# A change to a kernel

A Trainium2 kernel in raw Bass. Each change is traced through the code before it is run; then its result is given, and at the end why.

## The inputs

From the reference program:

~~~python
D_MODEL = 1024
BATCH = 1
SEQ = 1024
DEPTH = 1
CONV_WIDTH = D_MODEL
CONV_K = 3
N_Q_HEADS = 16
N_KV_HEADS = 4
HEAD_DIM = 64
ATTN_WIDTH = N_Q_HEADS * HEAD_DIM
KV_WIDTH = N_KV_HEADS * HEAD_DIM
WINDOW = 128
BLOCK = 128
N_BRANCHES = 2
EPS = 1e-6
NEG_INF = -1e30
IN_SIZES = (CONV_WIDTH, CONV_WIDTH, CONV_WIDTH, CONV_WIDTH,
            ATTN_WIDTH, KV_WIDTH, KV_WIDTH, ATTN_WIDTH,
            N_BRANCHES * D_MODEL)
IN_COLS = sum(IN_SIZES)
SPLIT_POINTS = tuple(int(c) for c in np.cumsum(IN_SIZES)[:-1])
N_MEM = 256
MIX_WIDTH = D_MODEL
POOL_WIDTH = MIX_WIDTH // 2
POOL_GROUPS = 4
POOL_GROUP_DIM = POOL_WIDTH // POOL_GROUPS
POOL_WINDOWS = (2, 4, 8, 16)
GLA_VALUE_WIDTH = MIX_WIDTH - POOL_WIDTH
GLA_KEY_WIDTH = GLA_VALUE_WIDTH // 2
GLA_HEADS = 4
GLA_DK = GLA_KEY_WIDTH // GLA_HEADS
GLA_DV = GLA_VALUE_WIDTH // GLA_HEADS
GLA_GATE_RANK = 16
GLA_GATE_NORMALIZER = 16.0
GLA_CHUNK = 64
OFF_Q = POOL_WIDTH
OFF_K = OFF_Q + GLA_KEY_WIDTH
XATTN_HEADS = 4
def setup_inputs(seed=0):
    out = dict(first_inputs(seed))
    for name, value in second_inputs(seed + 1).items():
        if name != "x":
            out[name + "_2"] = value
    return out
def setup_inputs(seed=0):
    import zlib
    import numpy as np
    out = dict(_drawn_inputs(seed))
    spreads = {}
    factors = {'q_norm_g': 8.0,
     'k_norm_g': 8.0,
     'sinks': 25.643,
     'gate_b': 8.0,
     'gk_b_2': 3.309,
     'gla_norm_w_2': 3.01,
     'norm_xattn_w_2': 8.0,
     'norm_mem_w_2': 7.201,
     'ffn_conv_b_2': 46.766,
     'norm_ffn_w_2': 8.0}
    for name, (base, spread) in spreads.items():
        noise = np.random.default_rng([zlib.crc32(name.encode()), seed]).standard_normal(out[name].shape)
        drawn = base * np.exp(spread * noise) if base else spread * noise
        out[name] = __import__('jax').numpy.asarray(drawn.astype(out[name].dtype))
    for name, factor in factors.items():
        out[name] = (out[name] * factor).astype(out[name].dtype)
    return out
~~~

## The kernel

This version passes the check below. Parts that the changes do not touch are left out, as marked.

~~~python
from contextlib import ExitStack
import concourse.bass as bass
from concourse import mybir
F32 = mybir.dt.float32
F32R = mybir.dt.float32r
U32 = mybir.dt.uint32
ALU = mybir.AluOpType
ACT = mybir.ActivationFunctionType
AX_X = mybir.AxisListType.X
P = 128
D = 1024
S = 1024
KT = D // P
HALF = 512
NB = S // P
EPS = 1e-6
NEG = -1e30
V_C, B_C, C_C, Z_C, Q_C, K_C, V_A, Z_A, G_A, G_B = 0, 8, 16, 24, 32, 40, 42, 44, 52, 60
HEADS, KV, DH = 16, 4, 64
MEM = 256
POOL_WINDOWS = (2, 4, 8, 16)
CHUNK = 64
XHEADS, XD = 4, 256
# ... lines 24 to 32 stand in the diff
T_WO = T_YA + 16
T_P = T_WO + 8
T_GL = T_P + 4
T_QK = T_GL + 1
T_V = T_QK + 4
T_R = T_V + 4
# ... lines 39 to 66 left out
class Tally:
    def __init__(self, eng, sem):
        self.eng, self.sem, self.base, self.n, self.i, self.per = eng, sem, 0, 0, None, 0
# ... lines 70 to 72 left out
    def add(self, ins):
        self.n += 1
        ins.then_inc(self.sem, 1)
    def link(self, ins):
        self.add(ins)
        self.eng.wait_ge(self.sem, self.value())
# ... lines 79 to 85 left out
def hybrid_then_mixer_kernel(nc, x, norm_g, w_in, conv_w, q_norm_g, k_norm_g, sinks, w_conv_out, w_attn_out,
# ... lines 87 to 91 left out
    with ctx:
        def sem(name):
            return ctx.enter_context(nc.semaphore(name))
        BIG = KT * S * 4
# ... lines 96 to 99 left out
        A, B, C, DD, E = (base0 + n * BIG for n in range(5))
        WRING = base0 + 5 * BIG
        def at(name, shape, dtype, offset):
            size = 4
            for n in shape[1:]:
                size *= n
            assert offset + size <= end0, (name, offset + size - end0)
            return nc.alloc_sbuf_tensor_at(name, shape, dtype, offset=offset)
# ... lines 108 to 112 left out
        def keep(name, shape, dtype):
            t = at(name, shape, dtype, top[0])
            size = 4
            for n in shape[1:]:
                size *= n
            top[0] += (size + 31) // 32 * 32
            return t
        R = keep("R", [P, S], F32)
        ident = keep("ident", [P, P], F32)
        ones = keep("ones", [P, P], F32)
        head_ones = keep("head_ones", [P, P], F32)
# ... lines 124 to 130 stand in the diff
        gcols = keep("gcols", [P, 2], F32)
        gkq = keep("gkq", [P, 1], F32)
        eps = keep("eps", [P, 1], F32)
        idle_act = keep("idle_act", [P, 8], F32)
        idle_dve = keep("idle_dve", [P, 8], F32)
        holds = [0]
        rq = keep("rq", [P, NB, 2, 4, 2], F32)
        small = keep("small", [P, 7, 2, 4], F32)
# ... lines 139 to 148 left out
        TMP = top[0]
# ... lines 150 to 152 left out
        vraw = at("vraw", [P, 2, S], F32, TMP)
# ... lines 154 to 157 left out
        cv = at("cv", [P, S + 2], F32, TMP + 4 * S)
        zt = at("zt", [P, S], F32, E + 24576)
        th = at("th", [P, S], F32, E + 28672)
        h1 = at("h1", [P, HALF], F32, TMP + 8 * S + 32)
        xhi = at("xhi", [P, KT, S], F32R, A)
        xlo = at("xlo", [P, KT, S], F32R, B)
        xraw = at("xraw", [P, NB, D], F32, C)
        xt32 = at("xt32", [P, KT, S], F32, E)
# ... lines 166 to 178 stand in the diff
        qhd = [at(f"q_hi_twice{n}", [P, 4 * P], F32R, E + 20480 + 2048 * n) for n in range(2)]
        qlo = [at(f"qlo{n}", [P, 4 * P], F32R, TMP + 8 * S + 32 + 2048 * n) for n in range(2)]
        ohi = at("ohi", [P, KT, S], F32R, DD)
        olo = at("olo", [P, KT, S], F32R, E)
        yc32 = at("yc32", [P, KT, S], F32, E)
# ... lines 184 to 242 left out
        HB = NB // 2
# ... lines 244 to 249 left out
        def ps(n):
            return bank[n // 2][:, n % 2, :]
# ... lines 252 to 259 left out
        s_acc = sem("acc_ready")
        s_free = sem("acc_free")
        s_pt = sem("params_transposed")
        s_pcol = sem("pcol_ready")
# ... lines 264 to 275 left out
        s_r = sem("r_ready")
        s_dve = sem("dve_order")
        s_ksq = sem("k_squares")
        s_kms = sem("k_mean_square")
        s_krs = sem("k_root")
        s_kn = sem("k_normed")
        s_khi = sem("k_hi")
# ... lines 283 to 290 stand in the diff
        s_phi = sem("unit_hi")
        s_plo = sem("unit_lo")
        s_vlo = sem("v_lo")
        s_s = sem("scores_ready")
# ... lines 295 to 378 left out
        s_gfin_loaded = sem("gfin_loaded")
        s_out_squared = sem("out_squared")
        s_out_normed = [sem(f"out_normed{n}") for n in range(2)]
        s_out_inverse = sem("out_inverse")
# ... lines 383 to 391 stand in the diff
        spill = nc.dram_tensor("x_spill", [P, KT * S], F32).ap()
        spill_v = spill.rearrange("p (k s) -> p k s", k=KT)
        conv_spill = nc.dram_tensor("conv_spill", [P, KT * S], F32).ap().rearrange("p (k s) -> p k s", k=KT)
        vo_spill = nc.dram_tensor("mem_v_out_spill", [P, KT * KT * P], F32).ap()\
            .rearrange("p (f k n) -> p f k n", f=KT, k=KT)
        block = ctx.enter_context(nc.Block())
        def cut(start, n):
            return slice(start, start + n) if isinstance(start, int) else bass.ds(start, n)
        def first_block(b):
            return isinstance(b, int)
# ... lines 402 to 409 left out
        def _(sp):
            def load(t, slot, src):
                if not isinstance(t, int) or t >= 2:
                    sp.wait_ge(s_wlo, t - 1)
                k = src.shape[1]
                sp.dma_start(wraw[slot][:, 0:k, :], src).then_inc(s_w[slot], 16)
            def loads(t0, n, *srcs):
                m = len(srcs)
                with sp.Fori(0, n // m) as i:
                    for j, (w, c, step) in enumerate(srcs):
                        load(m * i + (t0 + j), (t0 + j) % 2, w[:, :, bass.ds(i * step + c, 1), :]
                             .rearrange("p k t n -> p k (t n)"))
            x_v = x[0].rearrange("(b p) d -> p b d", p=P)
            def load_x(n):
                b, c = slice(n // 2 * 4, n // 2 * 4 + 4), slice(n % 2 * HALF, (n % 2 + 1) * HALF)
                sp.dma_start(xraw[:, b, c], x_v[:, b, c]).then_inc(s_x[n], 16)
            load(0, 0, w1[:, :, K_C, :])
            load_x(0)
            load_x(1)
            load(1, 1, w1[:, :, K_C + 1, :])
            load_x(2)
            load_x(3)
# ... lines 432 to 440 stand in the diff
            loads(T_YA, 16, (w1, G_A, 1), (tiles(w_conv_out[0]), 0, 1))
            wo = tiles(w_out[0])
            loads(T_WO, 8, (wo, 0, 2), (wo, 1, 2))
            win2 = w_in_2[0]
# ... lines 445 to 490 left out
        def _(pool):
            built = Tally(pool, s_const)
            built.link(pool.memset(ident[:, :], 0.0))
            built.link(pool.affine_select(out=ident[:, :], in_=ident[:, :], compare_op=ALU.not_equal, fill=1.0,
                                          base=0, pattern=[[-1, P]], channel_multiplier=1))
            built.link(pool.memset(eps[:, :], EPS))
            built.link(pool.memset(ones[:, :], 1.0))
            built.link(pool.memset(head_ones[:, :], 0.0))
            built.link(pool.memset(half_sel[:, :], 0.0))
# ... lines 500 to 505 stand in the diff
            built.link(pool.affine_select(out=mask_rest[:, :], in_=mask_rest[:, :], compare_op=ALU.is_ge, fill=NEG,
                                          base=P, pattern=[[-1, 2 * P]], channel_multiplier=1))
            built.link(pool.memset(mask_first[:, 0:P], NEG))
            built.link(pool.tensor_copy(mask_first[:, P:2 * P], mask_rest[:, P:2 * P]))
            assert built.n == CONSTS
# ... lines 511 to 519 left out
            for dst, src in late:
                pool.dma_start(dst, src).then_inc(s_par2, 16)
# ... lines 522 to 530 left out
            pool.wait_ge(s_sf, KV)
# ... lines 532 to 544 left out
            pool.wait_ge(s_acc, 2 * T_YA)
# ... lines 546 to 549 left out
            pool.wait_ge(s_acc, 2 * T_WO)
# ... lines 551 to 558 left out
            pool.wait_ge(s_acc, 2 * T_P)
# ... lines 560 to 563 left out
            pool.wait_ge(s_acc, 2 * T_XQ)
# ... lines 565 to 577 left out
            pool.wait_ge(s_acc, 2 * T_LAST)
# ... lines 579 to 581 left out
        def _(pe):
            def each(sem, base):
                return lambda k, h: None if h else (sem, base + k + 1)
            def dense(t, slot, hi, lo, k_tiles=KT, ready=None, banks=None):
                pe.wait_ge(s_wlo, t + 1)
                for h in range(2):
                    if banks is CONV_BANKS and h == 1:
                        pe.wait_ge(s_free, 2 * t)
                    elif not isinstance(t, int) or t >= 2:
                        pe.wait_ge(s_free, 2 * t + (h - 3))
                    acc = ps(2 * slot + h if banks is None else banks[slot][h])
                    for k in range(k_tiles):
                        if ready is not None and ready(k, h) is not None:
                            pe.wait_ge(*ready(k, h))
                        xh, xl = hi[:, k, h * HALF:(h + 1) * HALF], lo[:, k, h * HALF:(h + 1) * HALF]
                        pe.matmul(acc, whi[slot][:, k, :], xh, start=(k == 0), stop=False)
                        pe.matmul(acc, whi[slot][:, k, :], xl, start=False, stop=False)
                        last = pe.matmul(acc, wlo[slot][:, k, :], xh, start=False, stop=(k == k_tiles - 1))
                    last.then_inc(s_acc, 1)
# ... lines 601 to 605 left out
            pe.wait_ge(s_const, CONSTS)
            pe.wait_ge(s_par1, 16)
            pe.transpose(ps(7)[:, 0:KT], rows[0:KT, 0, :], ident[0:KT, 0:KT]).then_inc(s_pt, 1)
            def ring_bank(user):
                at_ = ring.index(user)
                if at_ == 3:
                    pe.wait_ge(s_pcol, 1)
                if at_ >= 4:
                    before = ring[at_ - 4]
                    if before == "r0":
                        pe.wait_ge(s_r, 1)
# ... lines 617 to 635 left out
            def key_step(t, n):
# ... lines 637 to 643 left out
                if k == KT - 1:
                    last.then_inc(s_acc, 1)
# ... lines 646 to 655 left out
            pe.wait_ge(s_r, 1)
            pe.wait_ge(s_par, 16 * (N_PAR - 1))
            pe.wait_ge(s_par2, 16 * N_PAR2)
            pe.transpose(ps(6)[:, 0:ROWS0], rows[0:ROWS0, 0, :], ident[0:ROWS0, 0:ROWS0])
            for n in range(2):
# ... lines 661 to 696 stand in the diff
                if u:
                    pe.wait_ge(s_sf, u)
                keys = slice(b * P, (b + 2) * P)
                for hh in range(4):
                    o = ps(4 + hh // 2)[:, (hh % 2) * 2 * P:(hh % 2 + 1) * 2 * P]
                    pe.matmul(o, qhd[u % 2][:, hh * P:(hh + 1) * P], kst[:, g, keys], start=True, stop=False)
                    last = pe.matmul(o, qlo[u % 2][:, hh * P:(hh + 1) * P], kst[:, g, keys], start=False, stop=True)
# ... lines 704 to 713 left out
            def weigh(u):
                b, g = u // 4, u % 4
                pe.wait_ge(s_ptlo, u + 1)
                if u:
                    pe.wait_ge(s_od, u)
                for kb in range(2):
                    pe.matmul(ps(3), vst[:, b + kb, g, :], pthi[:, kb, :], start=(kb == 0), stop=False)
# ... lines 721 to 731 stand in the diff
            weigh(last_u - 3)
            dense(T_Z, T_Z % 2, xhi, xlo, banks=CONV_BANKS)
            turn(last_u - 1)
            weigh(last_u - 2)
            pe.wait_ge(s_sf, last_u)
            dense(T_Z + 1, (T_Z + 1) % 2, xhi, xlo, banks=Z_BANKS)
            weigh(last_u - 1)
            dense(T_Z + 2, T_Z % 2, xhi, xlo)
# ... lines 740 to 751 left out
            with pe.Fori(0, 4) as i:
                for j in range(2):
                    dense(2 * i + (T_WO + j), (T_WO + j) % 2, mhi, mlo,
                          ready=lambda k, h: (s_mlo, k + h + 1) if h == 0 or k == KT - 1 else None)
# ... lines 756 to 761 left out
            for h in range(2):
# ... lines 763 to 768 left out
                last.then_inc(s_acc, 1)
            pe.wait_ge(s_pw_loaded, 16)
            for g in range(4):
                for h in range(2):
                    n = 2 * g + h
                    pe.wait_ge(s_p_windows, g + 1)
                    if n == 0:
                        pe.wait_ge(s_r, 4)
# ... lines 777 to 853 left out
            def part(t, h, acc, hi, lo, sem, value):
# ... lines 855 to 1001 left out
            for n in FF_GROUPS:
# ... lines 1003 to 1014 left out
                with pe.Fori(0, 4) as i:
                    for j in range(2):
                        dense(2 * i + (t + j), (t + j) % 2, fhi, flo, k_tiles=n,
                              ready=lambda k, h, n=n, done=done: (s_ffn_lo, 2 * (done - n + k) + h + 1))
# ... lines 1019 to 1029 left out
            def last_steps(n, k0, k1):
# ... lines 1031 to 1039 left out
                if k1 == FF_GROUPS[-1]:
                    last.then_inc(s_acc, 2)
# ... lines 1042 to 1059 left out
        def _(act):
            def split(t, slot):
                act.wait_ge(s_w[slot], 16 * (t // 2 + 1))
                if t >= 2:
                    act.wait_ge(s_acc, 2 * (t - 1))
                n, m = 4 if T_W2P <= t < T_XQ else KT, 16 if t == T_GL else P
                act.activation(whi[slot][:, 0:n, 0:m], wraw[slot][:, 0:n, 0:m], ACT.Copy).then_inc(s_whi, 1)
            def split_at(i, m, t0):
                slot = t0 % 2
                act.wait_ge(s_w[slot], i * (8 * m) + 16 * (t0 // 2 + 1))
                act.wait_ge(s_acc, i * (2 * m) + 2 * (t0 - 1))
                act.activation(whi[slot][:, :, :], wraw[slot][:, :, :], ACT.Copy).then_inc(s_whi, 1)
# ... lines 1072 to 1077 left out
            def par(dst, src):
                act.dma_start(dst, src).then_inc(s_par if n_par[0] else s_par1, 16)
# ... lines 1080 to 1093 left out
            act.activation(pcol[:, 0:KT], ps(7)[:, 0:KT], ACT.Copy).then_inc(s_pcol, 1)
            act.wait_ge(s_pcol, 1)
            def x_square(b):
# ... lines 1097 to 1100 left out
                act.activation(sq[0][:, :], xraw[:, b, :], ACT.Square, accum_out=xss[:, b:b + 1]).then_inc(s_sq, 1)
            for n in range(2 * KT):
# ... lines 1103 to 1115 left out
                if n == KT + 3 or n == 2 * KT - 1:
                    b = n - KT - 3
                    act.wait_ge(s_sq, b + 4)
                    act.activation(xroot[:, b:b + 4], xss[:, b:b + 4], ACT.Sqrt, bias=eps[:, 0:1],
                                   scale=1.0 / D).then_inc(s_rs, 1)
            act.wait_ge(s_acc, 3)
            split(2, 0)
            for t in range(2):
                act.wait_ge(s_free, 3 + t)
                act.activation(rk[t][:, :], kraw[:, t, :], ACT.Square).then_inc(s_ksq, 1)
            split(3, 1)
# ... lines 1127 to 1167 stand in the diff
                               ACT.Copy, scale=0.0)
            def unit_hi(b, g):
                if not first_block(b) or g >= 2:
                    hold(act, s_s, 4 * b + (g - 1))
                cur = cut(b * P, P)
# ... lines 1173 to 1183 left out
            def turned_hi(u):
# ... lines 1185 to 1187 left out
                act.activation(pthi[:, :, :], bank[3][:, :, :], ACT.Copy).then_inc(s_pthi, 1)
            def keep_o(u, b, g):
                q = 64 * (g % 2)
                cur = cut(b * P, P)
                act.activation(q32[q:q + 64, g // 2, :, cur],
                               ps(3)[64 - q:P - q, :].rearrange("p (h n) -> p h n", h=4), ACT.Copy).then_inc(s_oc, 1)
            def attend(b):
                for g in range(KV):
                    u = 4 * b + g
                    if first_block(b):
                        split(T_CONV + g + 1, (T_CONV + g + 1) % 2)
# ... lines 1199 to 1209 stand in the diff
            attend(0)
            with act.Fori(1, NB) as b:
                attend(b)
            last_u = 4 * NB
# ... lines 1214 to 1224 left out
            for i in range(2):
                for jj in range(4):
# ... lines 1227 to 1235 left out
                    act.activation(zth[:, :], zraw[:, :], ACT.Tanh, scale=0.5).then_inc(s_zt, 1)
                    hold(act, s_zof, i * 4 + (jj + 1))
                    act.activation(ohi[:, bass.ds(i * 4 + jj, 1), :].rearrange("p a n -> p (a n)"), zo[:, :],
                                   ACT.Copy).then_inc(s_zhi, 1)
            def gates(i, t0, g0, n0):
                for h in range(2):
                    hold(act, s_free, i * 4 + (2 * t0 + h + 1))
                    act.activation(tv[:, h * HALF:(h + 1) * HALF], tv[:, h * HALF:(h + 1) * HALF], ACT.Tanh,
                                   scale=0.5, bias=hgb[:, bass.ds(i + g0, 1)]).then_inc(s_gt, 1)
# ... lines 1245 to 1248 left out
            for h in range(2):
                half = slice(h * HALF, (h + 1) * HALF)
                for f in range(KT):
                    act.wait_ge(s_conv_back[4 * h + f // 2], 16)
                    act.activation(ohi[:, f, half], yc32[:, f, half], ACT.Copy).then_inc(s_chi, 1)
# ... lines 1254 to 1263 left out
            def merged_hi(f, n, cols):
                act.wait_ge(s_mg, n)
                act.activation(mhi[:, f, cols], merged[:, f, cols], ACT.Copy).then_inc(s_mhi, 1)
# ... lines 1267 to 1271 left out
            def residual(n, t0, hi, g):
                with act.Fori(0, 4) as i:
                    for j in range(2):
# ... lines 1275 to 1277 left out
                        act.activation(hi[:, bass.ds(f, 1), :], resid[:, bass.ds(f, 1), :], ACT.Copy,
                                       scale=pcol[:, bass.ds(f + g, 1)]).then_inc(s_xhi, 1)
                        hold(act, s_sum, f + (8 * n - 1))
                        act.activation(sq[j][:, :].rearrange("p (a n) -> p a n", a=1), resid[:, bass.ds(f, 1), :],
                                       ACT.Square).then_inc(s_sq, 1)
# ... lines 1283 to 1286 left out
            def log_gates(m):
                for h in range(2):
# ... lines 1289 to 1292 left out
                    act.activation(ghalf[:, :], ghalf[:, :], ACT.Ln, bias=ones[:, 0:1]).then_inc(s_gate_ln, 1)
            def gate_exps(m):
# ... lines 1295 to 1298 left out
                for h in range(2):
# ... lines 1300 to 1303 left out
                    act.activation(ghalf[:, :], gsum[:, half], ACT.Exp, scale=1.0 / 16).then_inc(s_gk_exp, 1)
                    act.wait_ge(s_gk_used, n + 1)
                    act.activation(ghalf[:, :], gsum[:, half], ACT.Exp, scale=-1.0 / 16)
                    act.activation(gk[:, m, half], gk[:, m, half], ACT.Exp, scale=1.0 / 16).then_inc(s_gk_exp, 1)
# ... lines 1308 to 1324 left out
            def gla_copy(b):
# ... lines 1326 to 1329 left out
                act.activation(gket[b % 2][:, :], ps(2)[:, 0:2 * P], ACT.Copy).then_inc(s_gla_copied, 1)
# ... lines 1331 to 1341 left out
            def gla_root(b):
# ... lines 1343 to 1345 left out
                act.activation(groot[:, :], bank[2][:, 0, 2 * P:2 * P + 4], ACT.Sqrt, bias=eps[:, 0:1],
                               scale=1.0 / P).then_inc(s_gla_o_root, 1)
# ... lines 1348 to 1422 left out
            for c in range(4):
                act.wait_ge(s_mem_turned, c + 1)
                for f in range(2 * c, 2 * c + 2):
                    last = act.activation(mthi[:, f, :], ps(4 + c)[:, (f % 2) * MEM:(f % 2 + 1) * MEM], ACT.Copy,
                                          scale=pcol[:, PCOL["norm_mem_w_2"] + f:PCOL["norm_mem_w_2"] + f + 1])
# ... lines 1428 to 1431 left out
            def x_exps(u):
# ... lines 1433 to 1436 left out
                for a in range(2):
                    b = 2 * j + a
                    last = act.activation(xsx[j % 2][:, a, :], ps(4 + j % 2)[:, a * MEM:(a + 1) * MEM], ACT.Exp,
                                          bias=nm[j % 2][:, a:a + 1], scale=xpos[:, b:b + 1],
# ... lines 1441 to 1479 left out
            def result_root(h):
                blocks = slice(HB * h, HB * h + HB)
# ... lines 1482 to 1484 left out
            def result_norm(b):
                act.wait_ge(s_out_inverse, b // HB + 1)
                act.activation(y[:, b, :], y[:, b, :], ACT.Copy, scale=oinv[:, b:b + 1]).then_inc(s_out_normed[1], 1)
            root(3)
            t, done = T_FF, 0
            for n in FF_GROUPS:
                with act.Fori(0, n) as i:
# ... lines 1492 to 1496 left out
                    for h in range(2):
# ... lines 1498 to 1500 left out
                        act.activation(fhi[:, bass.ds(i, 1), h * HALF:(h + 1) * HALF]
                                       .rearrange("p a n -> p (a n)"), yv[:, h * HALF:(h + 1) * HALF],
                                       ACT.Copy).then_inc(s_ffn_hi, 1)
# ... lines 1504 to 1527 left out
        def _(dve):
            order = Tally(dve, s_dve)
            def split(t, slot):
                dve.wait_ge(s_whi, t + 1)
                n = 4 if isinstance(t, int) and T_W2P <= t < T_XQ else KT
                if isinstance(t, int) and t == T_GL:
                    dve.tensor_tensor(whi[slot][:, :, 16:32], wraw[slot][:, :, 0:16],
                                      whi[slot][:, :, 0:16].bitcast(F32), ALU.subtract).then_inc(s_wlo, 1)
                    return
                dve.tensor_tensor(wlo[slot][:, 0:n, :], wraw[slot][:, 0:n, :], whi[slot][:, 0:n, :].bitcast(F32),
                                  ALU.subtract).then_inc(s_wlo, 1)
            def evac(t, h, slot, dst, parts=(0, P), bank_at=None):
                dve.wait_ge(s_acc, 2 * t + (h + 1))
                lo, hi = parts
                acc = ps(2 * slot + h if bank_at is None else bank_at)
                ins = dve.tensor_tensor(dst, acc[lo:hi, :], R[lo:hi, h * HALF:(h + 1) * HALF], ALU.mult)
                return ins
# ... lines 1545 to 1550 left out
            def inverse(n):
                for h in range(2):
                    dve.wait_ge(s_rs, 2 * n + h + 1)
                    dve.reciprocal(R[:, h * HALF:(h + 1) * HALF], ps(4 + h)).then_inc(s_r, 1)
                dve.wait_ge(s_r, 2 * n + 2)
# ... lines 1556 to 1567 left out
            def first_diag(h):
                dve.wait_ge(s_rs, h + 1)
                blocks = slice(4 * h, 4 * h + 4)
                order.link(dve.reciprocal(xinv[:, blocks], xroot[:, blocks]))
                dve.tensor_tensor(xdiag[:, h, :, :], ident[:, :].rearrange("p (a n) -> p a n", a=1)
                                  .broadcast_to([P, 4, P]), xinv[:, blocks].rearrange("p (b a) -> p b a", a=1)
                                  .broadcast_to([P, 4, P]), ALU.mult).then_inc(s_sum, 4)
            def first_r(h):
                dve.wait_ge(s_ms, h + 1)
                dve.tensor_copy(R[:, h * HALF:(h + 1) * HALF], ps(4 + ring.index(f"r{h}") % 4)).then_inc(s_r, 1)
                dve.wait_ge(s_r, h + 1)
            def keys(t, h):
                dve.wait_ge(s_acc, 2 * h + t + 1)
                half = slice(h * HALF, (h + 1) * HALF)
                dve.tensor_tensor(kraw[:, t, half], ps(2 * t + h), R[:, half], ALU.mult).then_inc(s_free, 1)
# ... lines 1583 to 1590 left out
            keys(0, 0)
            keys(1, 0)
            first_diag(1)
            dve.wait_ge(s_par2, 16 * N_PAR2)
            order.link(dve.tensor_tensor(gkq[:, :], gcols[:, 0:1], gcols[:, 1:2], ALU.mult))
            split(2, 0)
# ... lines 1597 to 1640 stand in the diff
                dve.wait_ge(s_phi, 4 * b + (g + 1))
                dve.tensor_tensor(qlo[g % 2][q:q + 64, :].rearrange("p (h n) -> p h n", h=4), q32[q:q + 64, g // 2, :, cur],
                                  qhd[g % 2][q:q + 64, :].bitcast(F32).rearrange("p (h n) -> p h n", h=4),
                                  ALU.subtract).then_inc(s_plo, 1)
            def sum_o(u, b, g):
# ... lines 1646 to 1684 left out
            def conv_part(b, g):
# ... lines 1686 to 1688 left out
                dst = (tv, zt, zt, zt)[g]
                for h in range(2):
                    evac(t, h, 0, dst[:, hs[h]], bank_at=CONV_BANKS[g % 2][h]).then_inc(s_free, 1)
                dve.wait_ge(s_free, 8 * b + (2 * (T_CONV + g) + 2))
# ... lines 1693 to 1708 left out
            def attend(b):
                for g in range(KV):
                    u = 4 * b + g
                    split(u + (T_CONV + 1), (g + 1) % 2)
                    unit_lo(b, g)
                    if not first_block(b) or g >= 1:
                        normalise(u - 1, (g - 1) % 2)
                    if not first_block(b) or g >= 2:
# ... lines 1717 to 1725 stand in the diff
            attend(0)
            with dve.Fori(1, NB) as b:
                order.enter(b, 18, 1)
                attend(b)
# ... lines 1730 to 1746 left out
            for i in range(2):
                for jj in range(4):
# ... lines 1749 to 1762 left out
                    dve.tensor_tensor(olo[:, fs, :].rearrange("p a n -> p (a n)"), zo[:, :],
                                      ohi[:, fs, :].rearrange("p a n -> p (a n)").bitcast(F32),
                                      ALU.subtract).then_inc(s_zlo, 1)
            def branch(t0, n0, last):
                def merge(i, h):
                    dve.wait_ge(s_gt, i * 2 + (n0 + h + 1))
                    dve.wait_ge(s_acc, i * 4 + (2 * t0 + 2 + h + 1))
# ... lines 1770 to 1780 left out
                def gate_evac(i):
                    for h in range(2):
                        evac(2 * i + t0, h, t0 % 2, tv[:, h * HALF:(h + 1) * HALF]).then_inc(s_free, 1)
                def conv_lo(h):
                    half = slice(h * HALF, (h + 1) * HALF)
                    for f in range(KT):
                        dve.wait_ge(s_chi, KT * h + f + 1)
                        dve.tensor_tensor(olo[:, f, half], yc32[:, f, half], ohi[:, f, half].bitcast(F32),
                                          ALU.subtract).then_inc(s_clo, 1)
# ... lines 1790 to 1823 left out
            def residual(n, t0, hi, lo, g):
                with dve.Fori(0, 4) as i:
                    for j in range(2):
# ... lines 1827 to 1830 left out
                        for h in range(2):
                            dve.wait_ge(s_acc, 2 * t + (h + 1))
# ... lines 1833 to 1837 left out
            dve.wait_ge(s_late, LATE_CONSTS)
            order.link(dve.memset(stats[:, :], 0.0))
            inverse(1)
            for g, w in enumerate(POOL_WINDOWS):
                t, slot = T_P + g, (T_P + g) % 2
                for h in range(2):
                    evac(t, h, slot, pool32[:, g, h * HALF:(h + 1) * HALF]).then_inc(s_free, 1)
# ... lines 1845 to 1847 left out
                while step < w:
                    dst = bufs[0][:, :]
# ... lines 1850 to 1912 left out
            for n in range(T_QK + 1, T_W2P - 1):
                dst = qk32[:, n - T_QK, :] if n < T_V else gv32[:, n - T_V, :] if n < T_R else r32[:, n - T_R, :]
# ... lines 1915 to 2169 left out
            def result_sum(h):
                blocks = slice(HB * h, HB * h + HB)
                dve.tensor_reduce(osum[:, blocks], osq[:, blocks, :], AX_X, ALU.add).then_inc(s_out_summed, 1)
            def result_inverse(h):
                blocks = slice(HB * h, HB * h + HB)
# ... lines 2175 to 2227 left out
~~~

## The check

Each version is built for the chip and then run in the instruction-level simulator with its race detector on. The run must end, and the outputs must be finite and agree with the reference within bounds. A version can fail by a data race, a semaphore race, a deadlock, NaN or inf, wrong values, a read of memory that it has not written, or a refusal by the build. The simulator fills memory that was never written with NaN and refuses most reads of bytes that still belong to an earlier tile.

## Change 1, to the kernel above

~~~diff
--- before.py
+++ after.py
@@ -24,9 +24,10 @@
 FF = 2816
 FF_TILES = FF // P
 FF_GROUPS = (8, 8, 6)
-T_KV = 0
-T_Q = T_KV + 4
-T_CONV = T_Q + 8
+Q_TILES = (2, 3, 4, 5, 6, 7, 10, 11)
+SUMS_BEHIND = (4, 4, 5, 6, 8, 9, 11, 12)
+V_TILES = (8, 9)
+T_CONV = 12
 T_Z = T_CONV + 32
 T_YB = T_Z + 8
 T_YA = T_YB + 16
@@ -124,7 +125,7 @@
         mask_rest = keep("mask_rest", [P, 2 * P], F32)
         late = top[0]
         mask_first = keep("mask_first", [P, 2 * P], F32)
-        half_sel = keep("half_sel", [P, 30], F32)
+        sel_r = keep("half_select", [P, 30], F32R)
         pcol = keep("pcol", [P, PCOLS], F32)
         hgb = keep("hgb", [P, 16], F32)
         sink = keep("sink", [P, HEADS], F32)
@@ -166,13 +167,17 @@
         xdiag = at("x_diag", [P, 2, 4, P], F32, TMP + 4 * S)
         xss, xroot, xinv = (at(name, [P, NB], F32, TMP + 13824 + 32 * n)
                             for n, name in enumerate(("x_square_sums", "x_root", "x_inverse")))
+        xinv2 = at("x_inverse_square", [P, NB], F32, TMP + 13824 + 96)
+        half_sel = at("half_sel", [P, 30], F32, TMP + 13824 + 128)
         q32 = at("q32", [P, 2, 4, S], F32, C)
-        sqq = at("sqq", [P, 2, 4, S], F32, E)
+        qsq = [at(f"q_squares{n}", [P, S], F32, E + 4096 + 4096 * n) for n in range(2)]
+        qsq_lo = [at(f"q_squares_lo{n}", [P, S], F32R, E + 4096 + 4096 * n) for n in range(2)]
+        qsq_hi = [at(f"q_squares_hi{n}", [P, S], F32R, E + 12288 + 4096 * n) for n in range(2)]
+        qsum = at("q_sums", [8, S], F32, E + 28672)
         kst = at("k_stacked", [P, KV, P + S], F32R, DD)
         vst = at("v_stacked", [P, NB + 1, KV, P], F32R, DD + 18432)
         kraw = at("kraw", [P, 2, S], F32, DD + 18432)
         rk = [at("rk0", [P, S], F32, DD + 26624), at("rk1", [P, S], F32, TMP + 8 * S)]
-        sq16 = at("sq16", [16, S], F32, TMP + 8 * S)
         Sx = [at(f"Sx{n}", [P, 4, 2 * P], F32, E + 4096 + 4096 * n) for n in range(2)]
         pthi = at("pthi", [P, 2, 4 * P], F32R, E + 12288)
         ptlo = at("ptlo", [P, 2, 4 * P], F32R, E + 16384)
@@ -283,8 +288,11 @@
         s_klo = sem("k_lo")
         s_qsq = sem("q_squares")
         s_qms = sem("q_mean_square")
-        s_q16 = sem("q_sums_copied")
-        s_q16t = sem("q_sums_turned")
+        s_qsq_hi = sem("q_squares_hi")
+        s_qsq_lo = sem("q_squares_lo")
+        s_qsum = sem("q_sums_copied")
+        s_qsum_t = sem("q_sums_turned")
+        s_qvar = sem("q_sums_scaled")
         s_qrs = sem("q_root")
         s_vt = sem("v_transposed")
         s_v = sem("v_ready")
@@ -383,9 +391,11 @@
         s_out_summed = sem("out_summed")
         s_out_root = sem("out_root")
         CONV_BANKS = ((0, 1), (2, 1))
+        V_BANKS = (4, 5, 4, 5)
+        SUM_BANKS = (4, 6)
         Z_BANKS = ((0, 1), (2, 4))
         ring = list(range(15)) + ["r0", 15, "r1"]
-        CONSTS, LATE_CONSTS = 15, 19
+        CONSTS, LATE_CONSTS = 16, 19
         def tiles(w):
             return w.rearrange("(k p) (t n) -> p k t n", p=P, n=P)
         w1 = tiles(w_in[0])
@@ -432,9 +442,9 @@
             for f in range(KT):
                 sp.wait_ge(s_xc, f + 5)
                 sp.dma_start(spill_v[:, f, :], xt32[:, f, :]).then_inc(s_spill, 16)
-            load(2, 0, w1[:, :, V_A, :])
-            load(3, 1, w1[:, :, V_A + 1, :])
-            loads(T_Q, 8, (w1, Q_C, 2), (w1, Q_C + 1, 2))
+            for t in range(2, T_CONV):
+                c = Q_C + Q_TILES.index(t) if t in Q_TILES else V_A + t - V_TILES[0]
+                load(t, t % 2, w1[:, :, c, :])
             loads(T_CONV, 32, (w1, V_C, 1), (w1, C_C, 1), (w1, B_C, 1), (w1, Z_C, 1))
             loads(T_Z, 8, (w1, Z_A, 2), (w1, Z_A + 1, 2))
             loads(T_YB, 16, (w1, G_B, 1), (tiles(w_attn_out[0]), 0, 1))
@@ -500,6 +510,7 @@
             for h in range(2):
                 built.link(pool.memset(head_ones[64 * h:64 * h + 64, 64 * h:64 * h + 64], 1.0))
                 built.link(pool.memset(half_sel[64 * h:64 * h + 64, 14 + h:15 + h], 1.0))
+            built.link(pool.tensor_copy(sel_r[:, :], half_sel[:, :]))
             built.link(pool.memset(mask_rest[:, :], 0.0))
             built.link(pool.affine_select(out=mask_rest[:, :], in_=mask_rest[:, :], compare_op=ALU.is_gt, fill=NEG,
                                           base=0, pattern=[[1, 2 * P]], channel_multiplier=-1))
@@ -661,36 +672,54 @@
                 m = 4 * FF_TILES
                 last = pe.transpose(ps(7)[:, n * m:(n + 1) * m], rows[0:m, 1 + n, :], ident[0:m, 0:m])
             last.then_inc(s_pt, 1)
-            dense(2, 0, xhi, xlo, ready=lambda k, h: (s_free, 3) if h and k == 0 else None)
-            dense(3, 1, xhi, xlo)
-            pe.wait_ge(s_ksq, 2)
-            pe.wait_ge(s_r, 2)
-            pe.wait_ge(s_pcol, 2)
-            for n in range(4):
-                pe.matmul(ps(4 + n), head_ones[:, :], rk[n // 2][:, (n % 2) * HALF:(n % 2 + 1) * HALF],
-                          start=True, stop=True).then_inc(s_kms, 1)
-            with pe.Fori(0, 4) as i:
-                for j in range(2):
-                    dense(2 * i + (T_Q + j), (T_Q + j) % 2, xhi, xlo)
-            pe.wait_ge(s_qsq, 8)
-            pe.wait_ge(s_free, 2 * T_CONV)
-            for h in range(2):
-                for j in range(8):
-                    last = pe.matmul(ps(h)[0:16, :], half_sel[:, 14 - 2 * j:30 - 2 * j],
-                                     sqq[:, j // 4, j % 4, h * HALF:(h + 1) * HALF], start=(j == 0), stop=(j == 7))
+            def key_sums():
+                pe.wait_ge(s_ksq, 2)
+                pe.wait_ge(s_r, 2)
+                pe.wait_ge(s_pcol, 2)
+                for n in range(4):
+                    pe.matmul(ps(4 + n), head_ones[:, :], rk[n // 2][:, (n % 2) * HALF:(n % 2 + 1) * HALF],
+                              start=True, stop=True).then_inc(s_kms, 1)
+            def query_sums(n):
+                m = n % 4
+                pe.wait_ge(s_qsq_lo, n + 1)
+                if n == 0:
+                    pe.wait_ge(s_krs, 4)
+                if n == 4:
+                    pe.wait_ge(s_qsum, 2)
+                for h in range(2):
+                    for part in (qsq_hi, qsq_lo):
+                        last = pe.matmul(ps(6 + h)[0:8, :], sel_r[:, 14 - 2 * m:22 - 2 * m],
+                                         part[n % 2][:, h * HALF:(h + 1) * HALF],
+                                         start=(m == 0 and part is qsq_hi), stop=(m == 3 and part is qsq_lo))
                 last.then_inc(s_qms, 1)
-            pe.wait_ge(s_krs, 4)
-            for c in range(4):
+            def turn_sums(i):
+                pe.wait_ge(s_qsum, 2 * i + 2)
+                for b in range(NB):
+                    last = pe.transpose(ps(SUM_BANKS[i])[:, b * 8:(b + 1) * 8], qsum[:, b * P:(b + 1) * P],
+                                        ident[0:8, 0:8])
+                last.then_inc(s_qsum_t, 1)
+            def turn_v(c):
                 for n in range(4):
                     b, f = 2 * c + n // 2, n % 2
-                    last = pe.transpose(ps(4 + c)[:, n * P:(n + 1) * P], vraw[:, f, b * P:(b + 1) * P], ident[:, :])
+                    last = pe.transpose(ps(V_BANKS[c])[:, n * P:(n + 1) * P], vraw[:, f, b * P:(b + 1) * P], ident[:, :])
                 last.then_inc(s_vt, 1)
-            pe.wait_ge(s_q16, 2)
-            for b in range(NB):
-                last = pe.transpose(ps(3)[:, b * 16:(b + 1) * 16], sq16[:, b * P:(b + 1) * P], ident[0:16, 0:16])
-            last.then_inc(s_q16t, 1)
-            pe.wait_ge(s_klo, 4)
-            pe.wait_ge(s_vlo, 4)
+            dense(2, 0, xhi, xlo, ready=lambda k, h: (s_free, 3) if h and k == 0 else None)
+            key_sums()
+            for t in range(3, T_CONV):
+                dense(t, t % 2, xhi, xlo)
+                for n in range(8):
+                    if t == SUMS_BEHIND[n]:
+                        query_sums(n)
+                if t == 7:
+                    turn_sums(0)
+                if t == 10:
+                    pe.wait_ge(s_qvar, 1)
+                    pe.wait_ge(s_free, 2 * V_TILES[1] + 2)
+                    for c in range(2):
+                        turn_v(c)
+            for c in range(2, 4):
+                pe.wait_ge(s_vlo, c - 1)
+                turn_v(c)
             def scores(u):
                 b, g = u // 4, u % 4
                 pe.wait_ge(s_plo, u + 1)
@@ -721,11 +750,19 @@
                     last = pe.matmul(ps(3), vst[:, b + kb, g, :], ptlo[:, kb, :], start=False, stop=(kb == 1))
                 last.then_inc(s_o, 1)
             for u in range(4 * NB):
+                if u == 2:
+                    pe.wait_ge(s_qvar, 2)
                 if u >= 2:
                     turn(u - 2)
                 if u >= 3:
                     weigh(u - 3)
                 dense(u + T_CONV, u % 2, xhi, xlo, banks=CONV_BANKS)
+                if u == 0:
+                    query_sums(7)
+                    pe.wait_ge(s_klo, 4)
+                    pe.wait_ge(s_vlo, 4)
+                if u == 1:
+                    turn_sums(1)
                 scores(u)
             last_u = 4 * NB
             turn(last_u - 2)
@@ -1127,41 +1164,68 @@
             act.wait_ge(s_pt, 2)
             act.activation(pcol[:, KT:ROWS0], ps(6)[:, KT:ROWS0], ACT.Copy)
             act.activation(pcol[:, ROWS0:PCOLS], ps(7)[:, 0:PCOLS - ROWS0], ACT.Copy).then_inc(s_pcol, 1)
-            split(4, 0)
             act.wait_ge(s_spill, 16 * KT)
-            for n in range(4):
-                act.wait_ge(s_kms, n + 1)
-                act.activation(rk[n // 2][:, (n % 2) * HALF:(n % 2 + 1) * HALF], ps(4 + n), ACT.Sqrt,
-                               bias=eps[:, 0:1], scale=1.0 / DH).then_inc(s_krs, 1)
-            for n in range(8):
-                i, q, j = n // 4, 64 * (n % 4 // 2), n % 2
-                split(T_Q + n + 1, (T_Q + n + 1) % 2)
-                act.wait_ge(s_free, 2 * (T_Q + n + 1))
-                act.activation(sqq[q:q + 64, i, 2 * j:2 * j + 2, :], q32[q:q + 64, i, 2 * j:2 * j + 2, :],
-                               ACT.Square).then_inc(s_qsq, 1)
-                if n % 2 == 0:
-                    half = n % 4 // 2
-                    act.wait_ge(s_kn, n // 2 + 1)
-                    for p in range(2):
-                        last = act.activation(
-                            kst[64 * p:64 * p + 64, 2 * i + p, P + half * HALF:P + (half + 1) * HALF],
-                            kraw[64 * p:64 * p + 64, i, half * HALF:(half + 1) * HALF], ACT.Copy)
-                    last.then_inc(s_khi, 1)
-            zeros = ident[:, :].rearrange("p (a n) -> p a n", a=1).broadcast_to([P, KV, P])
-            act.activation(kst[:, :, 0:P], zeros, ACT.Copy, scale=0.0)
-            for h in range(2):
-                act.wait_ge(s_qms, h + 1)
-                act.activation(sq16[:, h * HALF:(h + 1) * HALF], ps(h)[0:16, :], ACT.Copy).then_inc(s_q16, 1)
-            act.wait_ge(s_klo, 4)
-            act.wait_ge(s_vt, 1)
-            act.activation(vst[:, 0, :, :], zeros, ACT.Copy, scale=0.0)
-            for c in range(4):
+            def q_square(n, h):
+                t = Q_TILES[n]
+                act.wait_ge(s_acc, 2 * t + h + 1)
+                if n >= 2:
+                    act.wait_ge(s_qms, n - 1)
+                act.activation(qsq[n % 2][:, h * HALF:(h + 1) * HALF], ps(2 * (t % 2) + h), ACT.Square)\
+                    .then_inc(s_qsq, 1)
+            def q_square_hi(n):
+                act.wait_ge(s_qsq, 2 * n + 2)
+                act.activation(qsq_hi[n % 2][:, :], qsq[n % 2][:, :], ACT.Copy).then_inc(s_qsq_hi, 1)
+            def q_sum(i):
+                act.wait_ge(s_qms, 4 * i + 4)
+                if i:
+                    act.wait_ge(s_qsum_t, i)
+                for h in range(2):
+                    act.activation(qsum[:, h * HALF:(h + 1) * HALF], ps(6 + h)[0:8, :], ACT.Copy).then_inc(s_qsum, 1)
+            def key_hi(m):
+                i, half = m // 2, m % 2
+                act.wait_ge(s_kn, m + 1)
+                for p in range(2):
+                    last = act.activation(
+                        kst[64 * p:64 * p + 64, 2 * i + p, P + half * HALF:P + (half + 1) * HALF],
+                        kraw[64 * p:64 * p + 64, i, half * HALF:(half + 1) * HALF], ACT.Copy)
+                last.then_inc(s_khi, 1)
+            def query_root(i):
+                act.wait_ge(s_qvar, i + 1)
+                part = rq[:, :, i, :, :].rearrange("p b h s -> p b (h s)")
+                act.activation(part, part, ACT.Sqrt, bias=eps[:, 0:1], scale=1.0 / DH).then_inc(s_qrs, 1)
+            def value_hi(c):
                 act.wait_ge(s_vt, c + 1)
                 act.activation(vst[:, 1 + 2 * c:3 + 2 * c, :, 0:DH],
-                               ps(4 + c).rearrange("p (b g n) -> p b g n", b=2, g=KV), ACT.Copy).then_inc(s_v, 1)
-            act.wait_ge(s_q16t, 1)
-            act.activation(rq[:, :, :, :, :].rearrange("p b g h s -> p (b g h s)"), ps(3)[:, 0:P], ACT.Sqrt,
-                           bias=eps[:, 0:1], scale=1.0 / DH).then_inc(s_qrs, 1)
+                               ps(V_BANKS[c]).rearrange("p (b g n) -> p b g n", b=2, g=KV), ACT.Copy).then_inc(s_v, 1)
+            zeros = ident[:, :].rearrange("p (a n) -> p a n", a=1).broadcast_to([P, KV, P])
+            for t in range(2, T_CONV):
+                if t in Q_TILES:
+                    for h in range(2):
+                        q_square(Q_TILES.index(t), h)
+                if t + 2 <= T_CONV:
+                    split(t + 2, t % 2)
+                if t in Q_TILES:
+                    q_square_hi(Q_TILES.index(t))
+                if t == 2:
+                    for n in range(4):
+                        act.wait_ge(s_kms, n + 1)
+                        act.activation(rk[n // 2][:, (n % 2) * HALF:(n % 2 + 1) * HALF], ps(4 + n), ACT.Sqrt,
+                                       bias=eps[:, 0:1], scale=1.0 / DH).then_inc(s_krs, 1)
+                if 3 <= t <= 6:
+                    key_hi(t - 3)
+                if t == 7:
+                    q_sum(0)
+                    act.activation(kst[:, :, 0:P], zeros, ACT.Copy, scale=0.0)
+                if t == 8:
+                    query_root(0)
+                if t == 9:
+                    act.wait_ge(s_klo, 4)
+                    act.activation(vst[:, 0, :, :], zeros, ACT.Copy, scale=0.0)
+                if t == 10:
+                    for c in range(2):
+                        value_hi(c)
+            for c in range(2, 4):
+                value_hi(c)
             for n in range(2):
                 rows_off = slice(64 - 64 * n, P - 64 * n)
                 act.activation(qlo[n][rows_off, :].rearrange("p (h n) -> p h n", h=4), zeros[rows_off, :, :],
@@ -1199,11 +1263,15 @@
                     else:
                         split_at(b, 4, T_CONV + g + 1)
                     unit_hi(b, g)
+                    if first_block(b) and g == 0:
+                        q_sum(1)
                     if not first_block(b) or g >= 2:
                         turned_hi(u - 2)
                     if not first_block(b) or g >= 3:
                         keep_o(u - 3, b if g == 3 else b - 1, (g - 3) % 4)
                     exps(u, g % 2)
+                    if first_block(b) and g == 1:
+                        query_root(1)
                     if g == 3:
                         act.wait_ge(s_free, 8 * b + (2 * T_CONV + 8))
                         act.activation(th[:, :], zt[:, :], ACT.Tanh, scale=0.5).then_inc(s_ct, 1)
@@ -1597,44 +1665,77 @@
             first_r(1)
             keys(0, 1)
             keys(1, 1)
+            order.link(dve.tensor_tensor(xinv2[:, :], xinv[:, :], xinv[:, :], ALU.mult))
+            split(3, 1)
             dve.wait_ge(s_pcol, 2)
             order.link(dve.tensor_scalar(hgb[:, :], pcol[:, PCOL["gate_b"]:PCOL["gate_b"] + 16], 0.5, None, ALU.mult))
-            for t in range(2, 4):
-                split(t + 1, (t + 1) % 2)
-                for h in range(2):
-                    evac(t, h, t % 2, vraw[:, t % 2, h * HALF:(h + 1) * HALF]).then_inc(s_free, 1)
-            dve.wait_ge(s_krs, 4)
-            for n in range(8):
-                t, slot, i, half = T_Q + n, (T_Q + n) % 2, n // 4, n % 4 // 2
-                split(t + 1, 1 - slot)
-                cols = slice(half * HALF, (half + 1) * HALF)
-                keys = slice(P + half * HALF, P + (half + 1) * HALF)
-                if n % 2 == 0:
-                    order.link(dve.reciprocal(rk[i][:, cols], rk[i][:, cols]))
-                    dve.scalar_tensor_tensor(out=kraw[:, i, cols], in0=kraw[:, i, cols], scalar=gkq[:, 0:1],
-                                             in1=rk[i][:, cols], op0=ALU.mult, op1=ALU.mult).then_inc(s_kn, 1)
-                else:
-                    dve.wait_ge(s_khi, n // 2 + 1)
-                    for p in range(2):
-                        last = dve.tensor_tensor(kst[64 - 64 * p:P - 64 * p, 2 * i + p, keys],
-                                                 kraw[64 * p:64 * p + 64, i, cols],
-                                                 kst[64 * p:64 * p + 64, 2 * i + p, keys].bitcast(F32), ALU.subtract)
-                    last.then_inc(s_klo, 1)
-                q, j = 64 * half, n % 2
-                for h in range(2):
-                    for s in range(2):
-                        dst = q32[q:q + 64, i, 2 * j + s, h * HALF:(h + 1) * HALF]
-                        ins = evac(t, h, slot, dst, (64 * s, 64 * s + 64))
-                    ins.then_inc(s_free, 1)
-            for c in range(4):
+            def q_evac(n, h):
+                t, i, q, j = Q_TILES[n], n // 4, 64 * (n % 4 // 2), n % 2
+                dve.wait_ge(s_qsq, 2 * n + h + 1)
+                for s in range(2):
+                    ins = evac(t, h, t % 2, q32[q:q + 64, i, 2 * j + s, h * HALF:(h + 1) * HALF], (64 * s, 64 * s + 64))
+                ins.then_inc(s_free, 1)
+            def key_norm(m):
+                i, cols = m // 2, slice(m % 2 * HALF, (m % 2 + 1) * HALF)
+                order.link(dve.reciprocal(rk[i][:, cols], rk[i][:, cols]))
+                dve.scalar_tensor_tensor(out=kraw[:, i, cols], in0=kraw[:, i, cols], scalar=gkq[:, 0:1],
+                                         in1=rk[i][:, cols], op0=ALU.mult, op1=ALU.mult).then_inc(s_kn, 1)
+            def key_lo(m):
+                i, cols = m // 2, slice(m % 2 * HALF, (m % 2 + 1) * HALF)
+                keys = slice(P + m % 2 * HALF, P + (m % 2 + 1) * HALF)
+                dve.wait_ge(s_khi, m + 1)
+                for p in range(2):
+                    last = dve.tensor_tensor(kst[64 - 64 * p:P - 64 * p, 2 * i + p, keys],
+                                             kraw[64 * p:64 * p + 64, i, cols],
+                                             kst[64 * p:64 * p + 64, 2 * i + p, keys].bitcast(F32), ALU.subtract)
+                last.then_inc(s_klo, 1)
+            def q_square_lo(n):
+                dve.wait_ge(s_qsq_hi, n + 1)
+                dve.tensor_tensor(qsq_lo[n % 2][:, :], qsq[n % 2][:, :], qsq_hi[n % 2][:, :].bitcast(F32),
+                                  ALU.subtract).then_inc(s_qsq_lo, 1)
+            def query_var(i):
+                dve.wait_ge(s_qsum_t, i + 1)
+                sums_i = ps(SUM_BANKS[i])[:, 0:NB * 8].rearrange("p (b s h) -> p b h s", b=NB, s=2)
+                for s in range(2):
+                    last = dve.tensor_tensor(rq[:, :, i, :, s], sums_i[:, :, :, s],
+                                             xinv2[:, :].rearrange("p (b a) -> p b a", a=1).broadcast_to([P, NB, 4]),
+                                             ALU.mult)
+                last.then_inc(s_qvar, 1)
+            def query_inverse(i):
+                dve.wait_ge(s_qrs, i + 1)
+                part = rq[:, :, i, :, :].rearrange("p b h s -> p b (h s)")
+                order.link(dve.reciprocal(part, part))
+                order.link(dve.tensor_scalar(part, part, float(DH) ** -0.5, None, ALU.mult))
+            def value_lo(c):
                 dve.wait_ge(s_v, c + 1)
                 blocks = vst[:, 1 + 2 * c:3 + 2 * c, :, :]
-                dve.tensor_tensor(blocks[:, :, :, DH:P], ps(4 + c).rearrange("p (b g n) -> p b g n", b=2, g=KV),
+                dve.tensor_tensor(blocks[:, :, :, DH:P], ps(V_BANKS[c]).rearrange("p (b g n) -> p b g n", b=2, g=KV),
                                   blocks[:, :, :, 0:DH].bitcast(F32), ALU.subtract).then_inc(s_vlo, 1)
-            dve.wait_ge(s_qrs, 1)
-            rq_flat = rq[:, :, :, :, :].rearrange("p b g h s -> p (b g h s)")
-            order.link(dve.reciprocal(rq_flat, rq_flat))
-            order.link(dve.tensor_scalar(rq_flat, rq_flat, float(DH) ** -0.5, None, ALU.mult))
+            for t in range(2, T_CONV):
+                for h in range(2):
+                    if t in Q_TILES:
+                        q_evac(Q_TILES.index(t), h)
+                    else:
+                        evac(t, h, t % 2, vraw[:, t - V_TILES[0], h * HALF:(h + 1) * HALF]).then_inc(s_free, 1)
+                if t + 2 <= T_CONV:
+                    split(t + 2, t % 2)
+                if t in Q_TILES:
+                    q_square_lo(Q_TILES.index(t))
+                if t == 3:
+                    dve.wait_ge(s_krs, 4)
+                if 4 <= t <= 7:
+                    key_lo(t - 4)
+                if 3 <= t <= 6:
+                    key_norm(t - 3)
+                if t == 8:
+                    query_var(0)
+                if t == 9:
+                    query_inverse(0)
+                if t == 10:
+                    for c in range(2):
+                        value_lo(c)
+            for c in range(2, 4):
+                value_lo(c)
             def unit_lo(b, g):
                 cur = cut(b * P, P)
                 q = 64 * (g % 2)
@@ -1717,9 +1818,13 @@
                         turned_lo(u - 2)
                     if not first_block(b) or g >= 3:
                         sum_o(u - 3, b if g == 3 else b - 1, (g - 3) % 4)
+                    if first_block(b) and g == 1:
+                        query_var(1)
                     load_rq(b, g, g % 2)
                     maxima(b, g, g % 2)
                     conv_part(b, g)
+                    if first_block(b) and g == 1:
+                        query_inverse(1)
             dve.wait_ge(s_vt, 4)
             dve.memset(cv[:, 0:2], 0.0).then_inc(s_zlo, 1)
             dve.wait_ge(s_zlo, 1)
~~~

### Trace

1. Hunks in order.
- Constants: `T_KV`/`T_Q` go; `Q_TILES`, `SUMS_BEHIND`, `V_TILES` arrive; `T_CONV` stays 12.
- Memory: `sel_r` (F32R) takes `half_sel`'s kept place. `half_sel` and `xinv2` move to TMP+13952 and TMP+13920. `sqq`/`sq16` become `qsq`, `qsq_lo`, `qsq_hi`, `qsum` in E.
- Five new semaphores, two removed. `V_BANKS`, `SUM_BANKS`; CONSTS 16.
- SP: loads of tiles 2..11 unrolled in the new order.
- Pool: one copy into `sel_r`.
- PE: key sums, query sums, turned sums and V transposes between dense tiles and in u=0..2.
- ACT: squares from PSUM, `q_sum`, `query_root`, key and value hi; two calls in `attend`.
- DVE: `xinv2`, gated evacuations, lo parts, `query_var`, `query_inverse`; two calls in `attend`.

2. Weights. `Q_TILES.index(t)` gives Q columns 0..7 for tiles 2..7, 10, 11; tiles 8 and 9 take V_A and V_A+1. ACT splits 2 and 3 earlier, then `split(t + 2, t % 2)` for t=2..10 gives 4..12. DVE has split(2), the new split(3), then 4..12. `attend` begins at 13 on both engines. Tile 4's ACT split waits `s_acc` 6, which tile 2 reaches. The counts of `s_w`, `s_whi` and `s_wlo` stay one per tile.

3. Constants. The Pool chain gains exactly one `built.link`, so 15 becomes 16 and the assert agrees. `s_late` is a separate semaphore, so its count need not follow. `half_sel` is memset before the copy that reads it, and PE waits `s_const` 16 before any use of `sel_r`.

4. Does E overlap badly? `vst` runs DD+18432..DD+36864, so it covers E..E+4096. `qsq` fills E+4096..12288, `qsq_hi` E+12288..20480, `qhd` starts at E+20480, `qsum` is at E+28672..32768. They are disjoint. `xt32` lies beneath; ACT waits `s_spill` 16*KT before the first square, and the finished key matmuls already needed the hi/lo parts.

5. Reuse inside E. `q_square(n)` waits `s_qms` n-1, so the sums of n-2 have read both parts. The lo part overwrites `qsq` in place only after `s_qsq_hi`, when ACT has read it. Sx[0] overlays `qsq[0]` and is written after scores(0); PE issued query_sums(6) earlier and MATMULs complete in program order per the Trainium skill's TensorE page. query_sums(7) reads buffer 1 (E+8192 and E+16384) before scores(0), ahead of Sx[1] and `ptlo`. `th` over `qsum` comes at g=3, after the turned sums of u=1.

6. Is there a cycle? n=2 (t=4): ACT waits `s_qms` 1; PE runs dense(4), then query_sums(0), needing `s_qsq_lo` 1 from DVE t=2. n=5 (t=7) needs 4 sums; the fourth is behind tile 6. n=6 (t=10) needs 5; the fifth is behind tile 8. n=7 (t=11) needs 6; the sixth is behind 9. PE after tile 7 waits `s_qsum` 2; ACT t=7 needs `s_acc` 16 and `s_qms` 4, both met. The key chain at t=3: DVE evacuates, splits, makes the lo part, then norms; ACT has issued its split and hi part before waiting `s_kn` 1. At t=4 key_lo(0) needs only ACT's t=3. No cycle through t=11.

7. PSUM. Key sums leave banks 4..7 read by ACT (`s_krs` 4) before query_sums(0) takes 6 and 7. The second group waits `s_qsum` 2. Its start flag is at m=0 of the hi part only, its stop at m=3 of the lo part; each bank holds one group, so the zero region described on the Trainium skill's PSUM page clears nothing live. turn_sums(0) uses bank 4; turn_v(0) waits `s_qvar` 1. turn_v(2), turn_v(3) wait `s_vlo` 1 and 2. scores(0) waits `s_vlo` 4. turn_sums(1) overwrites bank 6 after `s_qsum` 4, and u=2 waits `s_qvar` 2 before turn(0). ACT reads of a dense bank precede the DVE evacuation through `s_qsq`, 2n+h+1.

8. The head of attend. PE u=0: dense(12) h=0 waits `s_free` 21, h=1 waits 24, both from the old tiles. ACT issues unit_hi(0,0), then q_sum(1) waits `s_qms` 8, fed by DVE's t=11 lo part. PE then reaches scores(0). At u=1 dense(13) h=1 waits `s_free` 26, from conv_part(0,0). DVE query_var(1) waits `s_qsum_t` 2, after that dense; its split(14) does not depend on it. ACT exps(1) follows DVE's maxima, then query_root(1); DVE's query_inverse(1) comes after conv_part(0,1). This closes.

9. Did removing ACT's `s_free` waits leave `q32` unordered for unit_hi? g=0 reads n=0,1, covered by `s_kn`. n=6 is covered by value_hi(3): `s_vt` 4 follows `s_vlo` 2, signalled by DVE after evacuating tile 10. n=7 is first needed at g=3; q_sum(1) has waited `s_qms` 8, behind `s_qsq_lo` 8, behind q_evac(7). Ordered.

10. Arithmetic. Slice 14-2m:22-2m places halves at rows 2m and 2m+1. Tile n is KV head 2i+m//2 with heads 2j+s, so the row equals 4*(m//2)+(2j+s). The rearrange `(b s h)` reads s as m//2 and h as 2j+s, written to `rq[.., i, h, s]`: the layout the old code gave. Raw squares times `xinv2`, token on the partition, equal squares of normalised q; then Sqrt with 1/DH and eps as before. Hi plus lo keeps precision. i=0 is ready at t=9; i=1 after g=1, before g=2.

11. Key and V storage. The zero block of `vst` overlays `kraw` and waits `s_klo` 4, set at DVE t=7, after all norms and lo parts. Later blocks cover `rk0`, also finished. `vraw` is read only after `s_free` 20. Zeroing `qlo` over `rk[1]` follows `s_kn` 4.

12. Remaining doubt: `xinv2` at TMP+13920 must survive until query_var(1). `qlo` ends at TMP+12320 and `cv` at TMP+8200. The placements of `tv` and other scratch are left out, as are the bodies of `load_rq` and `Tally.enter`; no printed line shows an overlap. Growth past the end of `x_inverse` is 152 bytes.

13. Forecast: no fault is found on printed lines. The riskiest new access is the reuse of bank 6 by turn_sums(1) and turn(0), closed by `pe.wait_ge(s_qsum, 2 * i + 2)` and `pe.wait_ge(s_qvar, 2)`. A pass is expected, with the unseen scratch as the main risk.

Verdict before the run: it passes the check (chance of passing: 82 in 100).

### Result

The version passed the check. It also gave the right result on a Trainium2 chip.

## Why change 1 passed

A near version failed with a data race:

~~~text
RaceCondition: Single-core race (core 0)
READ(vraw_85) without proper synchronization with prior op WRITE(vraw_85) which is DVE instruction #103, but this READ is only synchronized with DVE instructions through #102.
Prior Instruction I-11504 : DVE TensorTensor wait:S[acc_ready]>=19 out=[dt.float32@vraw_85_set+1024:[[2048, 128], [1, 512]]] in=[dt.float32@bank1_set:[[1024, 128], [1, 512]], dt.float32@R_55_set:[[1024, 128], [1, 512]]] op=AluOpType.mult  update:S[acc_free]++1
[cut]
~~~

From that version to this one:

~~~diff
--- before.py
+++ after.py
@@ -715,4 +715,5 @@
                 if t == 10:
                     pe.wait_ge(s_qvar, 1)
+                    pe.wait_ge(s_free, 2 * V_TILES[1] + 2)
                     for c in range(2):
                         turn_v(c)
~~~

The easiest place to break is `turn_v(0)` and `turn_v(1)`, which PE issues after tile 10. They read blocks 0 to 3 of both halves of `vraw`, so they need tile 9's first evacuation. With one `s_free` increment per half tile, that write brings the count to 19 and tile 9's second half brings it to 20. The line `pe.wait_ge(s_free, 2 * V_TILES[1] + 2)` asks for 20.

No other printed PE wait ahead of them reaches 19; `dense(11)` waits for 19 and 20, but it comes after them. `dense(10)` waits for 17 and 18, and for `s_wlo` 11, which comes from `split(10)` at t=8. `s_qvar` 1 comes from `query_var(0)`, also at t=8, before tile 9's evacuation.

The near version drops only that line. Its message names DVE #103, I-11504, with `wait:S[acc_ready]>=19` and output at +1024 elements: `vraw[:, 1, 0:512]`, tile 9, h=0. PE was ordered only through #102, likely the last multiply of `query_var(0)`. The reader is likely a transpose in `turn_v(0)`. The rule, that a cross-engine read must be ordered behind the write itself and not only behind an earlier instruction of that engine, comes from the message. The old kernel was protected by `pe.wait_ge(s_free, 2 * T_CONV)`, which waits for 24.

The trace in hindsight. The forecast was right. The deciding point is step 11, "`vraw` is read only after `s_free` 20"; it closes the risk that the near run exposes, though in one line without the count of 19 and 20. Step 13 ranked bank 6 as the riskiest access, while the near run shows a failure at `vraw`; the waits it quoted for bank 6 do stand. Step 12 rested on left-out scratch placements and on `Tally.enter`, and step 8 partly on the left-out bodies of `maxima` and `exps`; the passing run settles these for the simulator, and the result states separately that the chip gave the right result.

To carry over. When transposes move in among the tiles whose evacuations feed them, count the evacuation semaphore up to the last half tile they read, and check that some wait on the reading engine asks for that value. A wait on a later-named result, such as `s_qvar`, does not cover what its engine issues after it.
